# A change to a kernel

A Trainium2 kernel in Tile. Each change is traced through the code before it is run; then its result is given, and at the end why.

## The inputs

From the reference program:

~~~python
D_MODEL = 1024
BATCH = 1
SEQ = 512
DEPTH = 2
N_HEADS = 16
HEAD_DIM = D_MODEL // N_HEADS
D_FF = -(-8 * D_MODEL // (3 * 256)) * 256
N_A_LAYERS = DEPTH // 2
N_B_LAYERS = DEPTH - N_A_LAYERS
BLOCK = 128
ROPE_THETA = 10000.0
NORM_EPS = 1e-6
DILATED_BRANCHES = ((128, 1), (512, 4), (2048, 16))
kernel_name = "yoco_stickbreak_dilated_hybrid"
_drawn_inputs = setup_inputs
def setup_inputs(seed: int = 0) -> dict:
    key = jax.random.key(seed)
    ks = jax.random.split(key, 14)
    d, f = D_MODEL, D_FF
    nrm = lambda k, shape, fan: jax.random.normal(k, shape, jnp.float32) * fan ** -0.5
    gain = lambda k, shape: 1.0 + 0.02 * jax.random.normal(k, shape, jnp.float32)
    return {
        "x": jax.random.normal(ks[0], (BATCH, SEQ, d), jnp.float32),
        "norm_mix": gain(ks[1], (DEPTH, d)),
        "w_qkv_a": nrm(ks[2], (N_A_LAYERS, d, 3 * d), d),
        "w_o_a": nrm(ks[3], (N_A_LAYERS, d, d), d),
        "norm_kv": gain(ks[4], (d,)),
        "w_kv": nrm(ks[5], (d, 2 * d), d),
        "w_q_b": nrm(ks[6], (N_B_LAYERS, d, d), d),
        "w_o_b": nrm(ks[7], (N_B_LAYERS, d, d), d),
        "norm_ffn": gain(ks[8], (DEPTH, d)),
        "w_gate": nrm(ks[9], (DEPTH, d, f), d),
        "w_up": nrm(ks[10], (DEPTH, d, f), d),
        "w_down": nrm(ks[11], (DEPTH, f, d), f),
        "norm_final": gain(ks[12], (d,)),
    }
def setup_inputs(seed=0):
    import zlib
    import numpy as np
    out = dict(_drawn_inputs(seed))
    spreads = {}
    factors = {'norm_mix': 3.496, 'norm_kv': 8.0, 'norm_ffn': 3.107, 'norm_final': 2.889}
    for name, (base, spread) in spreads.items():
        noise = np.random.default_rng([zlib.crc32(name.encode()), seed]).standard_normal(out[name].shape)
        drawn = base * np.exp(spread * noise) if base else spread * noise
        out[name] = __import__('jax').numpy.asarray(drawn.astype(out[name].dtype))
    for name, factor in factors.items():
        out[name] = (out[name] * factor).astype(out[name].dtype)
    return out
~~~

## The kernel

This version passes the check below. Lines that stand in the diff are not repeated here, as marked.

~~~python
import numpy as np
from contextlib import ExitStack, contextmanager
import concourse.bass as bass
import concourse.tile as tile
from concourse import mybir
F = mybir.dt.float32
FR = mybir.dt.float32r
BF = mybir.dt.bfloat16
AF = mybir.ActivationFunctionType
OP = mybir.AluOpType
PSUM = bass.MemoryType.PSUM
D = 1024
S = 512
NH = 16
HD = 64
FF = 2816
NP = NH // 2
NF = FF // 128
EPS = 1e-6
PARTS = [(0, 6), (6, 12), (12, 18), (18, 22)]
NEG = -1.0e30
FILL = (3, 3)
O_ORDER = [(g, q) for g in range(3) for q in range(3)] + [(0, 3), (1, 3), (2, 3)] + [(3, q) for q in range(4)]
G_MIX0, G_MIX1, G_KV, G_FFN0, G_FFN1, G_FIN = (8 * i for i in range(6))
def ffn_order():
    seq = []
    done = 0
    for i, (a, b) in enumerate(PARTS):
        upto = min(b + 2, NF) if i + 1 < len(PARTS) else NF
        for f in range(done, upto):
            seq.append(("gu", f))
        done = upto
        seq.append(("dn", i))
    return seq
def mixer_order():
    return ([("qk", 0), ("v", 0), ("qk", 1), ("v", 1), ("qk", 2), ("qk", 3), ("v", 2), ("qk", 4), ("qk", 5),
             ("v", 3), ("qk", 6), ("qk", 7)] + [("o", g) for g in range(4)])
def raw_list():
    raws = []
    for layer in range(2):
        raws += [(kind, layer, i) for kind, i in mixer_order()]
        for kind, i in ffn_order():
            if kind == "gu":
                raws.append(("gu", layer, i))
            else:
                raws += [("dn", layer, i, n) for n in range(0, 8, 2)]
    return raws
def raw_width(r):
    if r[0] == "dn":
        a, b = PARTS[r[2]]
        return 2 * 128 * (b - a)
    return 2048
def pack_weights(w_qkv_a, w_o_a, w_kv, w_q_b, w_o_b, w_gate, w_up, w_down):
    def cols(m, n):
        k = m.shape[0] // 128
        return m[:, 128 * n:128 * n + 128].reshape(k, 128, 128).transpose(1, 0, 2).reshape(128, -1)
    def block(m, r):
        return m[:, 256 * r[2]:256 * r[2] + 256].reshape(8, 128, 256).transpose(1, 0, 2).reshape(128, -1)
    wq = [w_qkv_a[0][:, :D], w_q_b[0]]
    wk = [w_qkv_a[0][:, D:2 * D], w_kv[:, :D]]
    wv = [w_qkv_a[0][:, 2 * D:], w_kv[:, D:]]
    wo = [w_o_a[0], w_o_b[0]]
    parts = []
# ... lines 64 to 72 stand in the diff
            b = [block(wo[l], (0, 0, g)) for g in range(4)]
            t = [b[g][:, 512 * q:512 * q + 512] for g, q in O_ORDER[4 * r[2]:4 * r[2] + 4]]
        elif r[0] == "gu":
            t = [cols(w_gate[l], r[2]), cols(w_up[l], r[2])]
        else:
            a, b = PARTS[r[2]]
            m = w_down[l][128 * a:128 * b]
            t = [cols(m, r[3]), cols(m, r[3] + 1)]
            if crossed(r):
                h = t[0].shape[1] // 2
                t = [t[0][:, :h], t[1][:, :h], t[0][:, h:], t[1][:, h:]]
        parts.append(np.concatenate(t, axis=1).reshape(-1))
    return np.concatenate(parts)
def crossed(r):
# ... lines 87 to 104 stand in the diff
    sin = np.sin(ang).astype(np.float32).T
    cs = np.concatenate([np.tile(cos, (4, 1)), np.tile(np.concatenate([-sin, sin]), (2, 1))], axis=1)
    return np.ascontiguousarray(cst), np.ascontiguousarray(cs)
class Weights:
    RB = 2
    AHEAD = 3
    def __init__(self, tc, pool, wflat, gains):
        self.tc, self.nc, self.pool, self.w, self.gains = tc, tc.nc, pool, wflat, gains
        self.raws = raw_list()
        self.units = []
        for i, r in enumerate(self.raws):
            n = raw_width(r)
            for j in range(4):
                gain = None
                if r[1] == 1 and r[0] == "qk":
                    gain = ("k", (G_MIX1, G_KV)[j // 2] + 4 * (j % 2))
                elif r[1] == 1 and r[0] == "v":
                    gain = ("v", G_KV + 2 * j)
                self.units.append((i, j * n // 4, n // 4, gain))
        self.offs = np.concatenate([[0], np.cumsum([128 * raw_width(r) for r in self.raws])]).tolist()
        self.rt = {}
        self.wt = {}
        self.nraw = self.nprep = self.nsplit = self.nget = 0
    def load(self, pieces=1):
        i = self.nraw
        if i >= len(self.raws):
            return
        n = raw_width(self.raws[i])
        t = self.pool.tile([128, 2048], F, name="raw", bufs=self.RB)
        m = n // pieces
        def dma(j):
            self.nc.sync.dma_start(t[:, m * j:m * j + m], bass.AP(
                tensor=self.w.tensor, offset=self.w.offset + self.offs[i] + m * j, ap=[[n, 128], [1, m]]))
        self.rt[i] = t
        self.nraw += 1
        if pieces > 1:
            return [lambda j=j: dma(j) for j in range(pieces)]
        dma(0)
    def prep(self):
        u = self.nprep
        if u >= len(self.units):
            return
        i, o, n, gain = self.units[u]
        if i not in self.rt:
            return
        if gain and gain[0] == "k":
            v = self.rt[i][:, o:o + n].rearrange("p (k c) -> p k c", c=128)
            g = self.gains[:, gain[1]:gain[1] + 4]
            self.nc.gpsimd.tensor_mul(v, v, g[:, :, None].to_broadcast([128, 4, 128]))
        self.nprep += 1
    def split(self):
        u = self.nsplit
        nc = self.nc
        i, o, n, gain = self.units[u]
        while self.nraw <= i:
            self.load()
        while self.nprep <= u:
            self.prep()
        v = self.rt[i][:, o:o + n]
        hi = self.pool.tile([128, 512], FR, name="whi", bufs=self.AHEAD + 1)
        lo = self.pool.tile([128, 512], FR, name="wlo", bufs=self.AHEAD + 1)
        if gain and gain[0] == "v":
            for k in range(2):
                g = self.gains[:, gain[1] + k:gain[1] + k + 1]
                c = slice(256 * k, 256 * k + 256)
                nc.scalar.activation(hi[:, c], v[:, c], AF.Copy, scale=g)
                nc.vector.scalar_tensor_tensor(lo[:, c], v[:, c], g, hi[:, c].bitcast(F),
                                               op0=OP.mult, op1=OP.subtract)
        else:
            nc.scalar.activation(hi[:, :n], v, AF.Copy)
            nc.vector.tensor_sub(lo[:, :n], v, hi[:, :n].bitcast(F))
        self.wt[u] = (hi, lo)
        self.nsplit += 1
        if u % 4 == 3:
            self.load()
        self.prep()
        self.prep()
    def get(self, kind):
        u = self.nget
        while self.nsplit <= min(u + self.AHEAD, len(self.units) - 1):
            self.split()
        assert self.raws[self.units[u][0]][0] == kind, (self.raws[self.units[u][0]], kind)
        self.nget += 1
        return self.wt.pop(u)
def trunk(ctx, tc, xT, gains_d, wflat, cst_d, cs_d, outT):
    nc = tc.nc
# ... lines 191 to 197 stand in the diff
    X = sb.tile([128, 8, 2, 512], FR, name="X")
    VO = sb.tile([128, 9, 1024], FR, name="VO")
    R = sb.tile([128, 512], F, name="R")
    ACC = sb.tile([128, 512], F, name="ACC")
# ... lines 202 to 211 stand in the diff
    idf = cst[:, 128:256]
    maskB = cst[:, 256:768]
    W = Weights(tc, sb, wflat, gains)
    def TS():
        return sb.tile([128, 512], F, name="s", bufs=3)
    def T(name, dt=F, k=1):
        shape = [128, 512] if k == 1 else [128, k, 512]
        return rings["pool"].tile(shape, dt, name=name, bufs=rings["n"][name])
    @contextmanager
    def phase(name, n):
        with tc.tile_pool(name=name, bufs=1, reuse_waits="tile") as p:
            rings.update(pool=p, n=n)
            yield
    nz = [0]
    def zb():
        return ps.tile([128, 512], F, name="z", bufs=3)
    def tb():
        return ps.tile([128, 512], F, name="t", bufs=2)
    def zbank():
        nz[0] += 1
        return zb() if (nz[0] - 1) % 5 < 3 else tb()
    def pjbank():
        return ps.tile([128, 512], F, name="pj", bufs=2)
    def avbank():
        return ps.tile([128, 512], F, name="av", bufs=1)
    def mm(out, a, b, start, stop):
        pe.matmul(out, a, b, start=start, stop=stop, skip_group_check=True)
    def mm3(out, wh, wl, xh, xl, start, stop):
        mm(out, wh, xh, start, False)
        mm(out, wh, xl, False, False)
# ... lines 242 to 248 stand in the diff
        sp.dma_start(H[:, c, :], xT[:, c, :])
        if c % 2 == 0:
            first[c // 2]()
# ... lines 252 to 262 stand in the diff
            act.activation(X[:, c, 0, :], h, AF.Copy)
            dve.tensor_sub(X[:, c, 1, :], h, X[:, c, 0, :].bitcast(F))
        else:
            g = gains[:, gain + c:gain + c + 1]
            act.activation(X[:, c, 0, :], h, AF.Copy, scale=g)
            dve.scalar_tensor_tensor(X[:, c, 1, :], h, g, X[:, c, 0, :].bitcast(F),
                                     op0=OP.mult, op1=OP.subtract)
        square_chunk(c, eng)
    SQ = []
    def square_chunk(c, eng, alone=False):
        h = H[:, c, :]
        if alone:
            SQ.append(TS())
            act.activation(SQ[0], h, AF.Square)
        elif c == 0:
            act.activation(ACC, h, AF.Square)
        else:
# ... lines 280 to 286 stand in the diff
            for c in range(4):
                mm(p[:, c:c + 1], t[:, 128 * c:128 * c + 128], ones[:, 0:1], i == 0 and c == 0,
# ... lines 289 to 300 stand in the diff
        q = zbank()
        for c in range(4):
            pe.transpose(q[:, 128 * c:128 * c + 128], rtok[:, c:c + 1].to_broadcast([128, 128]), idf)
        act.activation(R, q, AF.Copy)
    def proj_pieces(done):
        st = {}
        def piece(j):
            if j == 0:
                st["p"] = pjbank()
            if j % 2 == 0:
                st["w"] = W.get("qk")
            wh, wl = st["w"]
            for k in (2 * j, 2 * j + 1):
                c = slice(128 * (k % 4), 128 * (k % 4) + 128)
                mm3(st["p"], wh[:, c], wl[:, c], X[:, k, 0, :], X[:, k, 1, :], k == 0, k == 7)
        return [lambda j=j: piece(j) for j in range(4)], lambda: done(st["p"])
    def split_base(t, scale):
        hl = T("hl", FR, 2)
        if scale == 1.0:
            act.activation(hl[:, 0, :], t, AF.Copy)
            dve.tensor_sub(hl[:, 1, :], t, hl[:, 0, :].bitcast(F))
        else:
            act.activation(hl[:, 0, :], t, AF.Copy, scale=scale)
            dve.scalar_tensor_tensor(hl[:, 1, :], t, scale, hl[:, 0, :].bitcast(F),
                                     op0=OP.mult, op1=OP.subtract)
        return hl
    MOV, STA = {}, {}
    def to_moving(p, hl):
        for i in range(2):
            t = T("mov", FR, 2)
            for j in range(2):
                sp.dma_start(t[64 * j:64 * j + 64].bitcast(F), hl[64 * i:64 * i + 64].bitcast(F))
            MOV[2 * p + i] = t
    def to_stationary(p, hl):
        for i in range(2):
            t = T("sta", FR)
            for j in range(2):
                sp.dma_start(t[64 * j:64 * j + 64, :].bitcast(F), hl[64 * i:64 * i + 64, j, :].bitcast(F))
            STA[2 * p + i] = t
    def scaled(p):
        t = T("tq")
        dve.tensor_mul(t, p, R)
        return t
    def rope(p):
        t0, sw, t1 = T("rp"), T("rp"), T("rp")
        act.activation(t0, p, AF.Copy)
        for g in range(4):
            sp.dma_start(sw[32 * g:32 * g + 32, :], t0[32 * (g ^ 1):32 * (g ^ 1) + 32, :])
        dve.tensor_mul(t1, p, CS[:, 0, :])
# ... lines 350 to 363 stand in the diff
            if j == 0:
                st["b"] = [bank(), bank()]
            if j % 2 == 0:
                st["w"] = W.get("v")
            wh, wl = st["w"]
            w = slice(256 * (j % 2), 256 * (j % 2) + 256)
            for c in range(4):
                x = slice(128 * c, 128 * c + 128)
                out = st["b"][c // 2][:, 256 * (c % 2):256 * (c % 2) + 256]
                mm(out, X[:, j, 0, x], wh[:, w], j == 0 and c % 2 == 0, False)
                mm(out, X[:, j, 0, x], wl[:, w], False, False)
                mm(out, X[:, j, 1, x], wh[:, w], False, j == 7)
        def done():
            for b in range(2):
                t = TS()
                for c in range(2):
                    n = slice(256 * c, 256 * c + 256)
                    act.activation(t[:, n], st["b"][b][:, n], AF.Copy, scale=rtok[:, 2 * b + c:2 * b + c + 1])
                for i in range(2):
                    v = VO[:, vslot(2 * g + i), 512 * b:512 * b + 512].rearrange("p (c e d) -> p c e d", c=2, e=4)
                    src = t.rearrange("p (c i h d) -> p c i h d", c=2, i=2, h=2)[:, :, i]
# ... lines 385 to 395 stand in the diff
        t = T("tf")
        act.activation(t[m], bank[c], AF.Copy)
        dve.tensor_add(ACC[m], bank[m], t[m])
        if i == 1:
# ... lines 400 to 579 stand in the diff
        vslot = lambda p: (slot0 + p) % 9
        oslot = lambda p: (slot0 + 8 + p) % 9
        with phase(f"at{layer}", B_RINGS if layer else A_RINGS):
            def whole(fs_done):
                for f in fs_done[0]:
# ... lines 585 to 591 stand in the diff
            for f in ends:
                f()
            whole(v_pieces(0, vslot, zbank))()
            whole(sta_pieces(layer, 1))()
            n_mov, n_sta = rings["n"]["mov"], rings["n"]["sta"]
            fill = []
            def later(pieces_done, after):
                pieces, done = pieces_done
                fill.extend((-1, f) for f in pieces[:-1])
                fill.append((after, lambda a=pieces[-1], b=done: (a(), b())))
            for kind, i in mixer_order()[2:]:
                if kind == "qk":
                    if i > 1:
                        later(sta_pieces(layer, i), 2 * i + 1 - n_sta)
                    later(mov_pieces(layer, i), 2 * i + 1 - n_mov)
                elif kind == "v":
                    later(v_pieces(i, vslot, pjbank), -1)
            ob = {}
            def o_piece(g, kp, n, bank=None):
                if n == 0:
                    ob[g, "w"] = W.get("o")
                    if kp == 0:
                        ob[g] = [bank(), bank()]
                wh, wl = ob[g, "w"]
                for kk in range(2):
                    k = 2 * kp + kk
                    c = slice(256 * kk + 128 * n, 256 * kk + 128 * n + 128)
                    o = VO[:, oslot(k), :]
                    mm3(ob[g][n], wh[:, c], wl[:, c], o[:, 0:512], o[:, 512:1024], k == 0, k == 7)
                if kp == 3:
                    residual(2 * g + n, ob[g][n])
                    norm_chunk(2 * g + n, gain_next, dve)
            for kp in range(3):
                for n in range(2):
                    fill.append((4 * kp + 5, lambda kp=kp, n=n: o_piece(0, kp, n, pjbank)))
            def filler(z):
                for _ in range(FILL[layer]):
                    if fill and fill[0][0] <= z:
                        fill.pop(0)[1]()
            def then():
                while fill:
# ... lines 633 to 643 stand in the diff
        def gu(f):
            banks = []
            for j in range(2):
                p = zbank()
                for k in range(8):
                    if k % 4 == 0:
                        wh, wl = W.get("gu")
                    c = slice(128 * (k % 4), 128 * (k % 4) + 128)
# ... lines 652 to 658 stand in the diff
            act.activation(t, t, AF.Silu)
            if f == NF - 1:
                act.activation(nrm[:, 12:13], t[:, 0:1], AF.Sqrt, bias=1.0, scale=0.0)
            pool.tensor_mul(t, t, R)
            dve.tensor_mul(t, t, pu)
            slot = cnt[0] % 9
            cnt[0] += 1
            g = VO[:, slot, :]
            act.activation(g[:, 0:512], t, AF.Copy)
            dve.tensor_sub(g[:, 512:1024], t, g[:, 0:512].bitcast(F))
            gs[f] = g
        def down(i):
            a, b = PARTS[i]
            m = b - a
            last = i == len(PARTS) - 1
            st = {}
            def half(n, j):
                wh, wl = W.get("dn")
                if j == 0:
                    st[n] = pjbank()
                for k in range(j * m // 2, j * m // 2 + m // 2):
                    c = slice(128 * (k - j * m // 2), 128 * (k - j * m // 2) + 128)
                    g = gs[a + k]
                    mm3(st[n], wh[:, c], wl[:, c], g[:, 0:512], g[:, 512:1024], k == 0, k == m - 1)
            order = [(n, j) for n in range(8) for j in range(2)]
            if last:
                order[:4] = [(0, 0), (1, 0), (0, 1), (1, 1)]
            for n, j in order:
                half(n, j)
                if j == 1:
                    residual(n, st[n])
                    if last:
                        done(n)
        for kind, i in ffn_order():
            (gu if kind == "gu" else down)(i)
    for c in range(8):
        norm_chunk(c, G_MIX0, dve)
    sp.dma_start(CS, cs_d.rearrange("p (a n) -> p a n", a=2))
    mixer(0, 0, G_FFN0)
    ffn(0, 0, lambda n: norm_chunk(n, None, dve))
    mixer(1, 4, G_FFN1)
    def last(n):
# ... lines 701 to 707 stand in the diff
def kernel(x, norm_mix, w_qkv_a, w_o_a, norm_kv, w_kv, w_q_b, w_o_b,
           norm_ffn, w_gate, w_up, w_down, norm_final):
    import concourse.bacc as _bacc
    from concourse.bass_utils import run_bass_kernel_spmd as _run
    a = [np.asarray(v) for v in (x, norm_mix, w_qkv_a, w_o_a, norm_kv, w_kv, w_q_b, w_o_b,
                                 norm_ffn, w_gate, w_up, w_down, norm_final)]
    (x, norm_mix, w_qkv_a, w_o_a, norm_kv, w_kv, w_q_b, w_o_b,
     norm_ffn, w_gate, w_up, w_down, norm_final) = a
    cst, cs = shape_constants()
    col = lambda g: g.reshape(8, 128).T
    arrays = {
        "xT": np.ascontiguousarray(x.reshape(S, 8, 128).transpose(2, 1, 0)),
        "gains": np.ascontiguousarray(np.concatenate(
            [col(norm_mix[0]), col(norm_mix[1]), col(norm_kv), col(norm_ffn[0]), col(norm_ffn[1]),
             col(norm_final)], axis=1)),
        "wflat": pack_weights(w_qkv_a, w_o_a, w_kv, w_q_b, w_o_b, w_gate, w_up, w_down),
        "cst": cst,
        "cs": cs,
    }
    nc = _bacc.Bacc("TRN2", target_bir_lowering=False, num_devices=1)
    ins = [nc.dram_tensor(k, v.shape, F, kind="ExternalInput").ap() for k, v in arrays.items()]
    out = nc.dram_tensor("outT", (128, 8, S), F, kind="ExternalOutput").ap()
    with tile.TileContext(nc) as tc, ExitStack() as ctx:
        trunk(ctx, tc, *ins, out)
    r = _run(nc, [arrays], core_ids=[0])
    o = np.asarray(r.results[0]["outT"])
    return np.ascontiguousarray(o.transpose(2, 1, 0).reshape(1, S, D))
~~~

## The check

Each version is built for the chip and then run in the instruction-level simulator with its race detector on. The run must end, and the outputs must be finite and agree with the reference within bounds. A version can fail by a data race, a semaphore race, a deadlock, NaN or inf, wrong values, a read of memory that it has not written, or a refusal by the build. The simulator fills memory that was never written with NaN and refuses most reads of bytes that still belong to an earlier tile. Tile gives a tile its slot at its first write; tiles of one tag take their slots in the order in which the code first writes them, while other ready work may be reordered; a deadlock over slots is found when the kernel is built.

## Change 1, to the kernel above

~~~diff
--- before.py
+++ after.py
@@ -64,9 +64,7 @@
     for r in raw_list():
         l = r[1]
         if r[0] == "qk":
-            t = [cols(wk[l], r[2]), cols(wq[l], r[2])]
-            if l == 1:
-                t = t[::-1]
+            t = [cols(wq[l], r[2]), cols(wk[l], r[2])]
         elif r[0] == "v":
             t = [block(wv[l], r)]
         elif r[0] == "o":
@@ -87,18 +85,16 @@
     return r[0] == "dn" and r[2] == len(PARTS) - 1 and r[3] == 0
 def shape_constants():
     i = np.arange(128)
-    tri = np.where(i[:, None] >= i[None, :], -1.0, 0.0)
     ones = np.ones((128, 128))
     ident = np.eye(128)
-    diag = np.where(i[:, None] >= i[None, :], NEG, 0.0)
-    negd = np.concatenate([np.full((128, 128), NEG), diag], axis=1)
+    diag = np.where(i[None, :] >= i[:, None], NEG, 0.0)
     blocks = []
     for off in (256, 256, 128, 0):
         d = off + i[:, None] - i[None, :]
         c = (d <= 128).astype(np.float64) + (d % 4 == 0) + (d % 16 == 0)
         c = np.where(d >= 0, c, 0.0)
         blocks.append(np.where(c > 0, np.log(np.maximum(c, 1.0)), NEG))
-    cst = np.concatenate([ones, ident] + blocks + [tri, negd], axis=1).astype(np.float32)
+    cst = np.concatenate([ones, ident] + blocks + [diag], axis=1).astype(np.float32)
     inv = np.float32(10000.0) ** (-np.arange(0, HD, 2, dtype=np.float32) / np.float32(HD))
     ang = np.arange(S, dtype=np.float32)[:, None] * inv[None, :]
     cos = np.cos(ang).astype(np.float32).T
@@ -191,7 +187,7 @@
     pe, act, dve, pool, sp = nc.tensor, nc.scalar, nc.vector, nc.gpsimd, nc.sync
     sb = ctx.enter_context(tc.tile_pool(name="sb", bufs=1))
     ps = ctx.enter_context(tc.tile_pool(name="ps", bufs=1, space=PSUM))
-    A_RINGS = {"z": 4, "tw": 2, "tf": 1, "tq": 1, "sh": 4, "sl": 4, "ah": 4, "al": 4, "hl": 1, "mov": 3, "sta": 4}
+    A_RINGS = {"z": 5, "w": 5, "tf": 1, "tq": 2, "ah": 4, "al": 4, "hl": 1, "mov": 4, "sta": 5}
     B_RINGS = {"z": 6, "tf": 1, "rp": 4, "ah": 4, "al": 4, "hl": 2, "mov": 4, "sta": 5}
     rings = {}
     H = sb.tile([128, 8, 512], F, name="H")
@@ -202,10 +198,8 @@
     CS = sb.tile([128, 2, 512], F, name="CS")
     gains = sb.tile([128, 48], F, name="gains")
     cst = sb.tile([128, 6 * 128], F, name="cst")
-    tri = sb.tile([128, 128], FR, name="tri")
-    nones = sb.tile([128, 128], FR, name="nones")
     idb = sb.tile([128, 128], BF, name="idb")
-    negd = sb.tile([128, 256], BF, name="negd")
+    maskA = sb.tile([128, 128], BF, name="maskA")
     rtok = sb.tile([128, 4], F, name="rtok")
     nrm = sb.tile([128, 13], F, name="nrm")
     ones = cst[:, 0:128]
@@ -242,7 +236,8 @@
         mm(out, wl, xh, False, stop)
     def copy_pool(out, in_):
         pool.tensor_scalar(out, in_, 1.0, 1.0, op0=OP.mult, op1=OP.mult)
-    nc.scalar.preload_act_table_set("natural_log_exp_and_others")
+    pool.memset(nrm[:, 12:13], 1.0)
+    act.activation(nrm[:, 12:13], nrm[:, 12:13], AF.Sqrt)
     sp.dma_start(gains, gains_d)
     first = W.load(4)
     for c in range(8):
@@ -252,11 +247,9 @@
     sp.dma_start(cst, cst_d[:, 0:768])
     W.load()
     tmp = TS()
-    sp.dma_start(tmp[:, 0:384], cst_d[:, 768:1152])
-    dve.tensor_copy(tri, tmp[:, 0:128])
-    pool.memset(nones.bitcast(F), -1.0)
+    sp.dma_start(tmp[:, 0:128], cst_d[:, 768:896])
     dve.tensor_copy(idb, idf)
-    dve.tensor_copy(negd, tmp[:, 128:384])
+    dve.tensor_copy(maskA, tmp[:, 0:128])
     def norm_chunk(c, gain, eng):
         h = H[:, c, :]
         if gain is None:
@@ -280,7 +273,7 @@
             t = TS()
             act.activation(t, h, AF.Square)
             eng.tensor_add(ACC, ACC, t)
-    def rstd(logs):
+    def rstd():
         p = zbank()
         sums = [ACC] + SQ
         for i, t in enumerate(sums):
@@ -289,12 +282,8 @@
                    i == len(sums) - 1)
         y, v, a = (nrm[:, 4 * i:4 * i + 4] for i in range(3))
         dve.tensor_scalar(v, p[:, 0:4], 1.0 / D, EPS, op0=OP.mult, op1=OP.add)
-        if logs:
-            act.activation(y, v, AF.Ln)
-            act.activation(y, y, AF.Exp, scale=-0.5)
-        else:
-            act.activation(y, v, AF.Sqrt)
-            dve.reciprocal(y, y)
+        act.activation(y, v, AF.Sqrt)
+        dve.reciprocal(y, y)
         dve.scalar_tensor_tensor(a, y, -0.5, y, op0=OP.mult, op1=OP.mult)
         dve.tensor_mul(v, a, v)
         dve.scalar_tensor_tensor(rtok, v, 1.5, y, op0=OP.add, op1=OP.mult)
@@ -350,14 +339,12 @@
         pool.tensor_mul(sw, sw, CS[:, 1, :])
         dve.tensor_add(t1, t1, sw)
         return t1
+    def position(layer, p):
+        return rope(p) if layer else scaled(p)
     def sta_pieces(layer, p):
-        if layer == 0:
-            return proj_pieces(lambda b: to_stationary(p, split_base(scaled(b), 1.0)))
-        return proj_pieces(lambda b: to_stationary(p, split_base(rope(b), 0.125)))
+        return proj_pieces(lambda b: to_stationary(p, split_base(position(layer, b), 0.125)))
     def mov_pieces(layer, p):
-        if layer == 0:
-            return proj_pieces(lambda b: to_moving(p, split_base(scaled(b), 0.125)))
-        return proj_pieces(lambda b: to_moving(p, split_base(rope(b), 1.0)))
+        return proj_pieces(lambda b: to_moving(p, split_base(position(layer, b), 1.0)))
     def v_pieces(g, vslot, bank):
         st = {}
         def piece(j):
@@ -385,11 +372,6 @@
                     act.activation(v[:, :, 0:4:3], src, AF.Copy)
                     dve.tensor_sub(v[:, :, 1:3], src, v[:, :, 0:4:3].bitcast(F))
         return [lambda j=j: piece(j) for j in range(8)], done
-    def av_unit(bank, v, c, local, wh, wl, o, n, start, stop):
-        lhs = v[:, 256 * c + 128 * local:256 * c + 128 * local + 128]
-        q0 = 512 - n
-        mm(bank[:, q0:512], lhs, wh[:, o:o + n], start, False)
-        mm(bank[:, q0:512], lhs, wl[:, o:o + n], False, stop)
     def fold(h, bank, oslot):
         p, i = divmod(h, 2)
         m, c = (slice(0, 64), slice(64, 128)) if i == 0 else (slice(64, 128), slice(0, 64))
@@ -400,180 +382,102 @@
             o = VO[:, oslot(p), :]
             act.activation(o[:, 0:512], ACC, AF.Copy)
             dve.tensor_sub(o[:, 512:1024], ACC, o[:, 0:512].bitcast(F))
-    def split3(src, n, names, eng):
-        hi = T(names[0], FR)
-        lo = T(names[1], FR)
-        if eng is pool:
-            copy_pool(hi[:, :n], src)
-        else:
-            act.activation(hi[:, :n], src, AF.Copy)
-        dve.tensor_sub(lo[:, :n], src, hi[:, :n].bitcast(F))
+    UNITS = [[(3, 0, 512)], [(2, 0, 384)], [(1, 0, 256), (0, 256, 256)]]
+    def scores(h, u):
+        k, q = MOV[h], STA[h]
+        b = zb()
+        for j, (i, o, n) in enumerate(UNITS[u]):
+            lhs = q[:, 128 * i:128 * i + 128]
+            mm(b[:, o:o + n], lhs, k[:, 0, :n], j == 0, False)
+            mm(b[:, o:o + n], lhs, k[:, 1, :n], False, True)
+        return b
+    def stick_breaking(h, u):
+        b = scores(h, u)
+        n = sum(128 * (i + 1) for i, _, _ in UNITS[u])
+        for i, o, _ in UNITS[u]:
+            mm(b[:, o + 128 * i:o + 128 * i + 128], idb, maskA, False, True)
+        stay, w = T("z"), T("w")
+        act.activation(stay[:, :n], b[:, :n], AF.Sigmoid, scale=-1.0)
+        act.activation(w[:, :n], b[:, :n], AF.Sigmoid)
+        res = {}
+        for i, o, _ in UNITS[u]:
+            e = o + 128 * (i + 1)
+            back = stay[:, o:e][:, ::-1]
+            dve.tensor_tensor_scan(back, back, back, 1.0, OP.mult, OP.bypass)
+            dve.tensor_mul(w[:, o:e - 1], stay[:, o + 1:e], w[:, o:e - 1])
+            res[i] = w[:, o:e]
+        return res
+    def softmax(h, u):
+        b = scores(h, u)
+        t = T("z")
+        st = sb.tile([128, 4, 2], F, name="st", bufs=6)
+        m = len(UNITS[u])
+        res = {}
+        for j, (i, o, _) in enumerate(UNITS[u]):
+            n = 128 * (i + 1)
+            res[i] = t[:, o:o + n]
+            dve.tensor_tensor_reduce(res[i], b[:, o:o + n], maskB[:, 512 - n:512], scale=1.0,
+                                     scalar=-3.0e38, op0=OP.add, op1=OP.max, accum_out=st[:, 0, j:j + 1])
+        dve.tensor_scalar(st[:, 1, :m], st[:, 0, :m], -1.0, None, op0=OP.mult)
+        for j, (i, _, _) in enumerate(UNITS[u]):
+            act.activation(res[i], res[i], AF.Exp, bias=st[:, 1, j:j + 1], accum_out=st[:, 2, j:j + 1])
+        dve.reciprocal(st[:, 3, :m], st[:, 2, :m])
+        for j, (i, _, _) in enumerate(UNITS[u]):
+            pool.tensor_scalar(res[i], res[i], st[:, 3, j:j + 1], 1.0, op0=OP.mult, op1=OP.mult)
+        return res
+    TBLOCKS = [[(3, 3, 128), (2, 2, 256), (3, 2, 384)], [(i, 1, 128 * (i - 1)) for i in (1, 2, 3)],
+               [(i, 0, 128 * i) for i in range(4)]]
+    TCOLS = [(128, 512), (0, 384), (0, 512)]
+    def transposed(pr, u):
+        b = tb()
+        for i, c, o in TBLOCKS[u]:
+            pe.transpose(b[:, o:o + 128], pr[i][:, 128 * c:128 * c + 128], idf)
+        s, e = TCOLS[u]
+        hi, lo = T("ah", FR), T("al", FR)
+        if u == 0:
+            pool.memset(hi[:, 0:128].bitcast(F), 0.0)
+            pool.memset(lo[:, 0:128].bitcast(F), 0.0)
+        act.activation(hi[:, s:e], b[:, s:e], AF.Copy)
+        dve.tensor_sub(lo[:, s:e], b[:, s:e], hi[:, s:e].bitcast(F))
         return hi, lo
-    def attention_a(filler, vslot, oslot, then):
-        AVW = {}
-        def stage_z(h, u):
-            q, k = MOV[h], STA[h]
-            b = zbank()
-            if u == 0:
-                chunks = [(2, 0, 256, 256), (3, 256, 256, 256)]
-            elif u == 1:
-                chunks = [(1, 0, 384, 128)]
-            else:
-                chunks = [(0, 0, 512, 0)]
-            first = True
-            for c, o, n, q0 in chunks:
-                lhs = k[:, 128 * c:128 * c + 128]
-                mm(b[:, o:o + n], lhs, q[:, 0, q0:q0 + n], first, False)
-                mm(b[:, o:o + n], lhs, q[:, 1, q0:q0 + n], False, False)
-                first = False
-                if c == 3:
-                    mm(b[:, o:o + 256], idb, negd, False, True)
-                else:
-                    mm(b[:, o:o + 128], idb, negd[:, 128:256], False, c < 2)
-            n = 384 if u == 1 else 512
-            t = T("z")
-            act.activation(t[:, :n], b[:, :n], AF.Abs)
-            act.activation(t[:, :n], t[:, :n], AF.Exp, scale=-1.0)
-            act.activation(t[:, :n], t[:, :n], AF.Ln, bias=1.0)
-            dve.scalar_tensor_tensor(t[:, :n], b[:, :n], 0.0, t[:, :n], op0=OP.max, op1=OP.add)
-            return (b, n) + split3(t[:, :n], n, ("sh", "sl"), pool)
-        def stage_c(u, s):
-            b, n = s[u][0], s[u][1]
-            if u == 0:
-                terms = [(tri, 0, 0, 256, 0), (nones, 0, 256, 256, 0), (tri, 0, 256, 256, 256)]
-            elif u == 1:
-                terms = [(nones, 0, 0, 256, 128), (nones, 0, 256, 256, 128), (tri, 1, 0, 384, 0)]
-            else:
-                terms = [(nones, 0, 0, 256, 256), (nones, 0, 256, 256, 256), (nones, 1, 0, 384, 128),
-                         (tri, 2, 0, 512, 0)]
-            for j, (m, su, o, w, bo) in enumerate(terms):
-                for part in range(2):
-                    mm(b[:, bo:bo + w], m, s[su][2 + part][:, o:o + w], False,
-                       j == len(terms) - 1 and part == 1)
-            t = T("tw")
-            act.activation(t[:, :n], b[:, :n], AF.Exp)
-            return split3(t[:, :n], n, ("ah", "al"), pool)
-        def av(h, part):
-            w, bank = AVW[h]
-            v = VO[:, vslot(h // 2), :]
-            i = h % 2
-            if part == 0:
-                av_unit(bank, v, 2, i, w[0][0], w[0][1], 0, 256, True, False)
-                av_unit(bank, v, 3, i, w[0][0], w[0][1], 256, 256, False, False)
-            elif part == 1:
-                av_unit(bank, v, 1, i, w[1][0], w[1][1], 0, 384, False, False)
-            else:
-                av_unit(bank, v, 0, i, w[2][0], w[2][1], 0, 512, False, True)
-                fold(h, bank, oslot)
-        SS = {}
-        for h in range(NH + 2):
+    AVBLOCKS = [[(2, 256, 256), (3, 0, 256)], [(1, 0, 384)], [(0, 0, 512)]]
+    def av(h, w, bank, u, vslot, oslot):
+        v = VO[:, vslot(h // 2), :]
+        for j, (c, o, n) in enumerate(AVBLOCKS[u]):
+            lhs = v[:, 256 * c + 128 * (h % 2):256 * c + 128 * (h % 2) + 128]
+            for part in range(2):
+                mm(bank[:, 512 - n:512], lhs, w[u][part][:, o:o + n], u == 0 and j == 0 and part == 0,
+                   u == 2 and part == 1)
+        if u == 2:
+            fold(h, bank, oslot)
+    def attention(layer, filler, vslot, oslot, then):
+        weights = softmax if layer else stick_breaking
+        P = {}
+        for h in range(NH + 1):
+            w = {}
             if h < NH:
-                SS[h] = {0: stage_z(h, 0)}
+                P[h] = weights(h, 0)
             filler(h - 1)
-            if 0 < h <= NH:
-                AVW[h - 1] = {0: stage_c(0, SS[h - 1])}
+            if h:
+                w[0] = transposed(P[h - 1], 0)
             if h < NH:
-                SS[h][1] = stage_z(h, 1)
+                P[h].update(weights(h, 1))
             filler(h - 1)
-            if 0 < h <= NH:
-                AVW[h - 1][1] = stage_c(1, SS[h - 1])
-                AVW[h - 1][2] = stage_c(2, SS[h - 1])
+            if h:
+                w[1] = transposed(P[h - 1], 1)
+                w[2] = transposed(P[h - 1], 2)
             if h < NH:
-                SS[h][2] = stage_z(h, 2)
+                P[h].update(weights(h, 2))
             if h == NH - 1:
                 then()
             filler(h)
-            if 0 < h <= NH:
-                AVW[h - 1] = (AVW[h - 1], avbank())
-                av(h - 1, 0)
-                av(h - 1, 1)
+            if h:
+                bank = avbank()
+                av(h - 1, w, bank, 0, vslot, oslot)
+                av(h - 1, w, bank, 1, vslot, oslot)
             filler(h)
-            if 0 < h <= NH:
-                av(h - 1, 2)
-    def attention_b(filler, vslot, oslot, then):
-        AVW = {}
-        def stage_z(h, u):
-            k, q = MOV[h], STA[h]
-            b = zb()
-            qs = [(3, 0, 512)] if u == 0 else [(2, 0, 384)] if u == 1 else [(0, 0, 256), (1, 256, 256)]
-            first = True
-            for i, o, n in qs:
-                lhs = q[:, 128 * i:128 * i + 128]
-                mm(b[:, o:o + n], lhs, k[:, 0, :n], first, False)
-                mm(b[:, o:o + n], lhs, k[:, 1, :n], False, True)
-                first = False
-            t = T("z")
-            st = sb.tile([128, 4, 2], F, name="st", bufs=6)
-            to = 0
-            res = {}
-            for j, (i, o, n) in enumerate(qs):
-                n = 128 * (i + 1)
-                dve.tensor_tensor_reduce(t[:, to:to + n], b[:, o:o + n], maskB[:, 512 - n:512], scale=1.0,
-                                         scalar=-3.0e38, op0=OP.add, op1=OP.max, accum_out=st[:, 0, j:j + 1])
-                res[i] = (t, to, n)
-                to += n
-            m = len(qs)
-            dve.tensor_scalar(st[:, 1, :m], st[:, 0, :m], -1.0, None, op0=OP.mult)
-            for j, (i, o, n) in enumerate(qs):
-                p, to, n = res[i]
-                act.activation(p[:, to:to + n], p[:, to:to + n], AF.Exp, bias=st[:, 1, j:j + 1],
-                               accum_out=st[:, 2, j:j + 1])
-            dve.reciprocal(st[:, 3, :m], st[:, 2, :m])
-            for j, (i, o, n) in enumerate(qs):
-                p, to, n = res[i]
-                pool.tensor_scalar(p[:, to:to + n], p[:, to:to + n], st[:, 3, j:j + 1], 1.0,
-                                   op0=OP.mult, op1=OP.mult)
-            return res
-        def stage_t(pr, u):
-            b = tb()
-            if u == 0:
-                blocks = [(2, 2, 0), (3, 2, 128), (3, 3, 256)]
-            elif u == 1:
-                blocks = [(i, 1, 128 * (i - 1)) for i in (1, 2, 3)]
-            else:
-                blocks = [(i, 0, 128 * i) for i in range(4)]
-            for i, c, o in blocks:
-                p, to, n = pr[i]
-                pe.transpose(b[:, o:o + 128], p[:, to + 128 * c:to + 128 * c + 128], idf)
-            n = 512 if u == 2 else 384
-            return split3(b[:, :n], n, ("ah", "al"), act)
-        def av(h, part):
-            w, bank = AVW[h]
-            v = VO[:, vslot(h // 2), :]
-            i = h % 2
-            if part == 0:
-                av_unit(bank, v, 2, i, w[0][0], w[0][1], 0, 256, True, False)
-                av_unit(bank, v, 3, i, w[0][0], w[0][1], 256, 128, False, False)
-            elif part == 1:
-                av_unit(bank, v, 1, i, w[1][0], w[1][1], 0, 384, False, False)
-            else:
-                av_unit(bank, v, 0, i, w[2][0], w[2][1], 0, 512, False, True)
-                fold(h, bank, oslot)
-        PR = {}
-        for h in range(NH + 2):
-            if h < NH:
-                PR[h] = stage_z(h, 0)
-            filler(h - 1)
-            if 0 < h <= NH:
-                AVW[h - 1] = {0: stage_t(PR[h - 1], 0)}
-            if h < NH:
-                PR[h].update(stage_z(h, 1))
-            filler(h - 1)
-            if 0 < h <= NH:
-                AVW[h - 1][1] = stage_t(PR[h - 1], 1)
-                AVW[h - 1][2] = stage_t(PR[h - 1], 2)
-            if h < NH:
-                PR[h].update(stage_z(h, 2))
-            if h == NH - 1:
-                then()
-            filler(h)
-            if 0 < h <= NH:
-                AVW[h - 1] = (AVW[h - 1], avbank())
-                av(h - 1, 0)
-                av(h - 1, 1)
-            filler(h)
-            if 0 < h <= NH:
-                av(h - 1, 2)
+            if h:
+                av(h - 1, w, bank, 2, vslot, oslot)
     def residual(n, p):
         dve.tensor_add(H[:, n, :], H[:, n, :], p)
     def mixer(layer, slot0, gain_next):
@@ -585,7 +489,7 @@
                     f()
                 return fs_done[1]
             ends = [whole(sta_pieces(layer, 0)), whole(mov_pieces(layer, 0))]
-            rstd(layer == 0)
+            rstd()
             if layer == 1:
                 dve.tensor_mul(CS[:, 0, :], CS[:, 0, :], R)
                 pool.tensor_mul(CS[:, 1, :], CS[:, 1, :], R)
@@ -633,11 +537,11 @@
                     fill.pop(0)[1]()
                 for kp in range(3):
                     for n in range(2):
-                        o_piece(1, kp, n, zbank)
-            (attention_a if layer == 0 else attention_b)(filler, vslot, oslot, then)
+                        o_piece(1, kp, n, zb)
+            attention(layer, filler, vslot, oslot, then)
             for g, kp in O_ORDER[6:]:
                 for n in range(2):
-                    o_piece(g, kp, n, zbank if g == 2 else pjbank)
+                    o_piece(g, kp, n, tb if g == 2 else pjbank)
     def ffn(layer, slot0, done):
         gs = {}
         cnt = [slot0]
@@ -652,7 +556,7 @@
                     mm3(p, wh[:, c], wl[:, c], X[:, k, 0, :], X[:, k, 1, :], k == 0, k == 7)
                 banks.append(p)
             if f == 0:
-                rstd(layer == 0)
+                rstd()
             pg, pu = banks
             t = TS()
             dve.tensor_mul(t, pg, R)
@@ -701,7 +605,7 @@
         square_chunk(n, dve, n == 7)
         act.activation(H[:, n, :], H[:, n, :], AF.Copy, scale=gains[:, G_FIN + n:G_FIN + n + 1])
     ffn(1, 4, last)
-    rstd(False)
+    rstd()
     for n in range(8):
         (pool if n in (1, 4) else dve).tensor_mul(H[:, n, :], H[:, n, :], R)
         sp.dma_start(outT[:, n, :], H[:, n, :])
~~~

### Trace

1. The hunks in diff order.
- `pack_weights`: "qk" is packed `[cols(wq), cols(wk)]` for both layers. Layer 0 was wk first.
- `shape_constants`: `tri` and `negd` go, `diag` is transposed, and cst is 896 columns wide.
- `A_RINGS`: new counts and a new tag "w". SBUF tiles `tri`, `nones`, `negd` go, and `maskA` BF [128,128] comes.
- Start: the table preload is replaced by a memset and a Sqrt on `nrm[:, 12:13]`. The constant load through `tmp` shrinks.
- `rstd`: only the Sqrt and reciprocal path remains.
- `position`, `sta_pieces`, `mov_pieces`: layer 0 now scales the stationary side.
- Attention: one loop for both layers, with `scores`, `stick_breaking`, `softmax`, `transposed`, `av`. Tags are z, w, ah, al, st, and the PSUM tags are z, t, av.
- Mixer: O group 1 uses `zb`, O group 2 uses `tb`.

2. Which side is q in layer 0? `ends` runs sta first, then mov, and each takes two `W.get("qk")` units. A raw holds wq in units 0-1 and wk in units 2-3. Hence STA = q and MOV = k. The layer-1 gain tuple `(G_MIX1, G_KV)[j // 2]` gives G_MIX1 to the first half, wq, as before. The factor 0.125 is applied once, to q. Roles agree with `k, q = MOV[h], STA[h]`.

3. Is the mask the right way round? `scores` puts queries on partitions and keys on columns. `mm(b[...], idb, maskA, ...)` adds maskA[p, col], and `diag` is NEG where col >= row. That is strictly causal, the transpose of the removed version, which had keys on partitions. Offsets `o + 128*i`: unit 0 gives 384:512, unit 1 gives 256:384, unit 2 gives 128:256 and 256:384. Each is the diagonal block of its query group.

4. Constants: six blocks fill columns 0:768 and `diag` is 768:896. The load is `cst_d[:, 768:896]` into `tmp[:, 0:128]`, copied to maskA before its first matmul. All bounds fit.

5. Written-bits in the score bank. Unit 2: i=1 writes 0:256 with start, which clears the whole bank's bits. i=0 writes 256:512 with start False, so its bits are clear and it overwrites. The second part then adds. The masks come with start False onto set bits and add. The Trainium skill's PSUM page says `last_mm` has no effect, so stop True before the mask changes nothing. The only start in the bank is the first matmul, so no partial sum is lost.

6. Stick-breaking arithmetic. Removed form: exp(z_j − sum over k ≥ j of softplus(z_k)) = sigmoid(z_j) · product over k > j of sigmoid(−z_k). New form: `stay` = sigmoid(−z). The scan on the reversed view makes stay[c] the product from c to e−1. Then w[c] is multiplied by stay[c+1] for c in o..e−2. Column e−1 has key 127 of the diagonal block, which is masked for every row, so w there is sigmoid(−1e30) = 0 and needs no factor. Masked `stay` is 1. The results are equal; products only underflow towards 0, with no inf and no log of zero.

7. The scan call: `dve.tensor_tensor_scan(back, back, back, 1.0, OP.mult, OP.bypass)`. State begins at 1.0, is multiplied by the element, and bypass should hand on that first result. Should bypass instead hand on the second operand, the result would be plain `stay` and the values wrong. The Trainium skill does not say which. All three views name the same bytes in the same order, so each element is read before it is replaced. Both inputs start in quadrant 0, so the vector page's hang rule has no two different quadrants. Step −1 appears there as a normal pattern; how `[:, ::-1]` is built is not shown. Some risk remains here.

8. `dve.tensor_mul(w[:, o:e - 1], stay[:, o + 1:e], w[:, o:e - 1])`: output and second input coincide exactly, and `stay` is another tile. For unit 2 the spans 0:256 and 256:384 do not touch each other. n = 384 covers both, and the sigmoids wrote all of it.

9. Transposes. Unit 0 writes 128:256 = (q3,k3), 256:384 = (q2,k2), 384:512 = (q3,k2); only 128:512 is read from PSUM. hi and lo 0:128 come from `pool.memset`, in SBUF, so Pool is legal. The memset through `bitcast(F)` on an FR tile has the form that `nones` had. AVBLOCKS: (2,256,256) takes k2 for q2,q3; (3,0,256) takes zeros for q2 and k3 for q3, both onto bank 256:512. Unit 1 uses 0:384 onto 128:512, unit 2 uses 0:512. Only the first matmul starts, and 0:256 is first touched with clear bits. Every byte read is written.

10. Are P's parts ready? At h, `transposed(P[h-1], 0)` needs i=3 and i=2, from units 0 and 1 of the previous trip. Units 1 and 2 need i=0..3, all present. At h=0 nothing is transposed; at h=16 only h−1 work runs. The old extra trip h=17 had only fillers, and `then()` emptied `fill` at h=15.

11. Ring "w", 5 slots. Trip h: w(h,0) makes 4 live, w(h,1) makes 5, then transposes 0, 1, 2 of h−1 read the old three, then w(h,2) takes a freed slot. `stay` dies within its unit, so z=5 suffices. "ah"/"al", 4 slots: three per head, and the fourth is taken before the previous av parts are all complete, but those come earlier in program order. No cycle.

12. mov 4 and sta 5 in layer 0: thresholds `2*i+1-n_sta` and `2*i+1-n_mov`. mov(i) enters at z ≥ 2i−3. The ring must then free heads 2i−4 and 2i−3. The last piece runs at `filler(h-1)` with h−1 = 2i−3, after `weights(h-1,2)` of the previous trip, so those readers are already issued. sta(i) at 2i−4 writes heads 2i, 2i+1 over 2i−5, 2i−4, also done. No wait points forward.

13. PSUM holding. `then()` at h=15 follows the last scores, and O group 1 holds two of three z banks. Afterwards only t banks are needed by transposes at h=16. Group 2 takes both t banks after the last transpose. Group 0 has pj and frees it at (0,3); group 3 takes pj later. Every holder finishes before ffn's `zbank` needs its bank.

14. SBUF in 2 KiB units, A before: 4+2+1+1+4+4+4+4+2+6+4 = 36. After: 5+5+1+2+4+4+2+8+5 = 36. Static tiles shrink.

15. `rstd`: y = 1/sqrt(v), then one Newton step, no leftover argument in any printed call. `nrm[:, 12:13]` is written by the memset before Sqrt reads it. Without the preload, table loads are placed by the compiler, as the ScalarE page describes. Layer 1's softmax keeps its offsets 0 and 256 and the same reductions.

16. Forecast: nothing found fails. The riskiest new access is the in-place reversed scan on `stay`, closed by identical operand views and by `op0=mult` from 1.0, with the meaning of bypass left as the residual doubt. A pass is expected; a wrong-value or build failure at that line is the alternative.

Verdict before the run: it passes the check (chance of passing: 80 in 100).

### Result

The version passed the check.

## Why change 1 passed

A near version deadlocked:

~~~text
DeadlockException: Deadlock detected!
Tile t_8245 (needed by I-8246, InstMatmult from kernel.py::434) is waiting for a slot of tag 't' (without tag= or offset=, a tile's tag is its name) of pool 'ps' (bufs=2); all of that tag's slots are held by t_8185, t_8186.
Tile whi_8364 (needed by I-8366, InstActivation from kernel.py::170) is waiting for a slot of tag 'whi' (without tag= or offset=, a tile's tag is its name) of pool 'sb' (bufs=4); all of that tag's slots are held by whi_8286, whi_8304, whi_8320, whi_8338.
[cut]
~~~

From that version to this one:

~~~diff
--- before.py
+++ after.py
@@ -538,9 +538,9 @@
                 for kp in range(3):
                     for n in range(2):
-                        o_piece(1, kp, n, zbank)
+                        o_piece(1, kp, n, zb)
             attention(layer, filler, vslot, oslot, then)
             for g, kp in O_ORDER[6:]:
                 for n in range(2):
-                    o_piece(g, kp, n, zbank if g == 2 else pjbank)
+                    o_piece(g, kp, n, tb if g == 2 else pjbank)
     def ffn(layer, slot0, done):
         gs = {}
~~~

The easiest place to break was the O projection started inside attention. At h = 15 `then()` takes two banks for O group 1, and they stay held until piece (1, 3), which is issued after `attention`. Trip h = 16 still needs tag "t" for three transposes. This version takes group 1 from `zb`, after the last scores, and group 2 from `tb`, after the last transpose. Groups 0 and 3 use `pj`.

The near version used `zbank`, whose `(nz[0] - 1) % 5` gives z for 0 to 2 and t for 3 and 4. Counting calls: layer 0 has rstd 2, V 2, group 1 calls 5 and 6 (t, z), group 2 calls 7 and 8; the FFN adds 46, reaching 54; layer 1's rstd and V reach 58. Its group 1 takes calls 59 and 60, both t. This matches `t_8185, t_8186` holding both slots while `t_8245` waits for a matmult, likely a transpose; the message names no head or layer. The `whi` line is likely the weight stream stuck behind.

In the old kernel 48 `zbank` calls in `attention_a` shifted layer 1's group 1 to calls 107 and 108, both z. The rule comes from code and message: a held slot must not wait on work that needs that slot.

The trace in hindsight. The forecast was right. Step 13 decided it: group 1 on z, group 2 on t after the last transpose. It did not count the rotation that `zbank` would have given.

Step 11 is false in "then transposes 0, 1, 2 of h−1 read the old three": transpose 0 is issued before w(h,1); only 1 and 2 follow. Five slots still suffice.

Step 12 is false in "The last piece runs at `filler(h-1)` with h−1 = 2i−3": the gate first opens at `filler(h)` with h = 2i−3, after `weights(h, 2)` of that same trip.

Step 15 is false in "Layer 1's softmax keeps its offsets 0 and 256": in unit 2 the removed code had i = 0 at PSUM column 0 and i = 1 at 256, with SBUF offsets 0 and 128. Now i = 1 is at 0 and i = 0 at 256 in both. This does no harm, since `scores`, `softmax` and the slices in `res` use the same offsets.

Step 7 left the meaning of `OP.bypass` as a guess; the pass settles it for the simulator, as well as the build of the reversed view. The chip's behaviour is not run.

To carry over. When a change removes calls to a bank picker that rotates by a running count, recount which tag each later call receives in every layer, and check any bank held across work that needs the same tag.
